# A change to a kernel

A Trainium2 kernel in Tile. Each change is traced through the code before it is run; then its result is given, and at the end why.

## The inputs

From the reference program:

~~~python
D_MODEL = 1024
BATCH = 1
SEQ = 512
DEPTH = 2
BLOCK_Q = 128
EPS = 1e-6
NEG_INF = -1e30
ROPE_THETA = 10000.0
MLA_HEADS = 8
MLA_Q_RANK = 256
MLA_KV_RANK = 128
MLA_NOPE = 64
MLA_ROPE = 32
MLA_QK = MLA_NOPE + MLA_ROPE
MLA_V = 64
SB_HEADS = 8
SB_DIM = 64
SB_WIDTH = SB_HEADS * SB_DIM
FOX_HEADS = 16
FOX_DIM = 64
FOX_WIDTH = FOX_HEADS * FOX_DIM
D_FF = ((8 * D_MODEL // 3 + 255) // 256) * 256
EVEN_IN = MLA_Q_RANK + MLA_KV_RANK + MLA_ROPE + 3 * SB_WIDTH
EVEN_OUT = MLA_HEADS * MLA_V + SB_WIDTH
ODD_IN = 3 * FOX_WIDTH + FOX_HEADS
ODD_OUT = FOX_WIDTH
DEPTH_2 = 1
N_MEM = 256
MLSTM_HEADS = 4
MLSTM_HEAD_DIM = D_MODEL // MLSTM_HEADS
MLSTM_DIM = MLSTM_HEADS * MLSTM_HEAD_DIM
MLSTM_CHUNK = 128
CONV_WIDTH = 4
SGU_GROUPS = 8
SGU_GROUP_DIM = D_MODEL // SGU_GROUPS
SGU_DIM = SGU_GROUPS * SGU_GROUP_DIM
SGU_CHUNK = 128
N_BRANCH = 2
IN_WIDTHS = (2 * MLSTM_DIM, MLSTM_DIM, MLSTM_DIM, MLSTM_HEADS, MLSTM_HEADS, SGU_DIM, SGU_DIM, N_BRANCH * D_MODEL)
def setup_inputs(seed=0):
    out = dict(first_inputs(seed))
    for name, value in second_inputs(seed + 1).items():
        if name != "x":
            out[name + "_2"] = value
    return out
def setup_inputs(seed=0):
    import zlib
    import numpy as np
    out = dict(_drawn_inputs(seed))
    spreads = {}
    factors = {'l0_mla_q_a_norm': 3.482,
     'l0_mla_q_norm': 2.677,
     'l0_mla_k_norm': 2.927,
     'norm_mix_g_2': 4.083,
     'b_gate_2': 8.0,
     'conv_b_2': 35.214,
     'mh_norm_g_2': 8.0,
     'sgu_norm_g_2': 5.923,
     'b_s_2': 5.2,
     'norm_x_g_2': 8.0,
     'norm_mem_g_2': 8.0,
     'norm_moe_g_2': 3.078,
     'b_rg_2': 29.988,
     'b_re_2': 19.912,
     'norm_f_g_2': 7.947}
    for name, (base, spread) in spreads.items():
        noise = np.random.default_rng([zlib.crc32(name.encode()), seed]).standard_normal(out[name].shape)
        drawn = base * np.exp(spread * noise) if base else spread * noise
        out[name] = __import__('jax').numpy.asarray(drawn.astype(out[name].dtype))
    for name, factor in factors.items():
        out[name] = (out[name] * factor).astype(out[name].dtype)
    return out
~~~

## The kernel

This version passes the check below. Parts that the changes do not touch are left out, as marked.

~~~python
from contextlib import ExitStack
import concourse.bass as bass
import concourse.tile as tile
from concourse import mybir
F32 = mybir.dt.float32
F32R = mybir.dt.float32r
BF = mybir.dt.bfloat16
I32 = mybir.dt.int32
U32 = mybir.dt.uint32
AF = mybir.ActivationFunctionType
ALU = mybir.AluOpType
AX = mybir.AxisListType
PSUM = bass.MemoryType.PSUM
D = 1024
# ... lines 15 to 22 left out
class K:
    def __init__(self, ctx, tc, a, o):
# ... lines 25 to 29 left out
        self.tmp = self.wstack.enter_context(tc.tile_pool(name="tmp", bufs=2))
# ... lines 31 to 33 left out
        self.pt = e(tc.tile_pool(name="pt", bufs=2, space=PSUM))
# ... lines 35 to 51 left out
        return self.pa.tile([128, 512], F32, name="at", tag="at")
    def mm(self):
        return self.ps.tile([128, 512], F32, name="mm", tag="mm")
    def tr(self):
        return self.pt.tile([128, 512], F32, name="tr", tag="tr")
# ... lines 57 to 67 left out
        for k0 in range(0, nk, kb):
# ... lines 69 to 92 left out
        for _ in self.ws_steps(*args, **kw):
            pass
    def ws_steps(self, src, nk, C, hT, evac, N=512):
# ... lines 96 to 107 left out
    def ts(self, *args, **kw):
        for _ in self.ts_steps(*args, **kw):
            pass
    def ts_steps(self, src, nk, C, hT, evac, nt=4, first=False, last=False, whole=False, bank=None):
# ... lines 112 to 121 left out
        for size in sizes:
            group = [kk for _ in range(size) for kk in next(pieces)]
            for t in range(nt):
                if group[0][0] == 0:
                    ps[t] = (bank or self.mm)()
                for k, hi, lo in group:
                    ah, al = hT(k)
                    sl = slice(t * 128, (t + 1) * 128)
# ... lines 130 to 135 left out
    def rstd(self, out, ss, n, act=False):
        nc = self.nc
        w = ss.shape[-1]
        P = ss.shape[0]
# ... lines 140 to 142 left out
        tt = nc.vector.tensor_tensor
# ... lines 144 to 157 left out
    def bcast(self, src, n, name, pool=None, tag=None, eng=None, bufs=1):
        t = (pool or self.tmp).tile([128, n], F32, name=name, tag=tag or name, bufs=bufs)
        (eng or self.nc.gpsimd).dma_start(t[:], bass.AP(tensor=src.tensor, offset=src.offset, ap=[[0, 128], [1, n]]))
        return t
    def norm_tile(self, src, gb, n=D, act=True):
        nc = self.nc
        xn = self.tmp.tile([128, D], F32, name="xn", tag="xn")[:, :n]
        ss = self.tmp.tile([128, 1], F32, name="ss", tag="ss", bufs=4)
        nc.scalar.activation(xn, src, AF.Square, accum_out=ss[:])
# ... lines 167 to 173 left out
    def to_T(self, src, nk, hi, lo, t):
        nc = self.nc
        for k0 in range(0, nk, 4):
            m = min(4, nk - k0)
            pt = self.tr()
# ... lines 179 to 188 left out
        with self.tc.high_priority(offset=500):
# ... lines 190 to 193 left out
    def ffn(self, g, wgu, wdn):
        nc = self.nc
        gb = self.bcast(g, D, "gb")
        with self.tc.tile_pool(name="ff", bufs=1) as fp:
            def pair():
                return (fp.tile([128, 512], F32R, name="fhi", tag="fhi", bufs=13),
                        fp.tile([128, 512], F32R, name="flo", tag="flo", bufs=13))
# ... lines 201 to 208 left out
            hT = self.norm_T(gb)
            for (b0, b1) in ((0, 6), (6, 11)):
                hs = []
                for b in range(b0, b1):
# ... lines 213 to 225 left out
                    if b == 0:
                        ps = [self.mm() for _ in range(4)]
                        for t in range(2):
                            sl = slice(t * 256, (t + 1) * 256)
# ... lines 230 to 239 left out
                for half in range(2):
                    def evac2(t, ps):
                        xs = self.x[:, t, half * 512:(half + 1) * 512]
# ... lines 243 to 249 left out
    def attn_steps(self, pool, pairs):
# ... lines 251 to 270 left out
        def turn(s, ps):
            i = s % 4
            out = []
            for h, p in enumerate(ps):
                pt = self.tr()
# ... lines 276 to 366 left out
    def heads_T(self, src, H, w, dst, t):
        nc = self.nc
        for h0 in range(0, H, 4):
            pt = self.tr()
# ... lines 371 to 377 left out
    def even_(self):
        nc, a, tc = self.nc, self.a, self.tc
        ex = tc.tile_pool
        hT = self.norm_T(self.bcast(a["l0_attn_norm"], D, "gb"), act=False)
# ... lines 382 to 392 left out
        with ex(name="e_act", bufs=1) as ea:
# ... lines 394 to 399 left out
            with ex(name="e_pre", bufs=1) as ep:
# ... lines 401 to 430 left out
                for g in range(2):
                    def ev_uq(t, ps):
                        x = ep.tile([128, 4, 96], F32, name="qtm", tag="qtm", bufs=3)
                        sc = ep.tile([128, 4, 96], F32, name="qsc", tag="qsc", bufs=2)
                        ss = ep.tile([128, 4], F32, name="ss4", tag="ss4", bufs=2)
# ... lines 436 to 445 left out
                    def ev_kv(t, ps):
                        x = ep.tile([128, 4, 96], F32, name="ktm", tag="qtm", bufs=3)
                        sc = ep.tile([128, 4, 96], F32, name="ksc", tag="qsc", bufs=2)
                        ss = ep.tile([128, 4], F32, name="ss4", tag="ss4", bufs=2)
# ... lines 450 to 469 left out
            with ex(name="e_at", bufs=1) as ep:
                self.mark("e.attn")
                pairs = [(96, lambda h, pr=pr: mq[:, 2 * pr + h, :], lambda h, pr=pr: mk[:, 2 * pr + h, :],
                          lambda h, b, pr=pr: mv[:, b, (2 * pr + h) * 64:(2 * pr + h + 1) * 64], ohi[:, pr], olo[:, pr]) for pr in range(4)]
                steps = self.attn_steps(ep, pairs)
# ... lines 475 to 486 left out
    def odd(self):
        nc, a, tc = self.nc, self.a, self.tc
        self.table("natural_log_exp_and_others")
        hT = self.norm_T(self.bcast(a["l1_attn_norm"], D, "gb"))
        with tc.tile_pool(name="o_act", bufs=1) as oa:
# ... lines 492 to 507 left out
            def vproj(b, **kw):
                return self.ts_steps(a["w_fv"][b], 8, 512, hT, lambda t, ps: self.copy(t, v[:, t, b * 512:(b + 1) * 512], ps[:]), **kw)
            for _ in vproj(0, first=True):
                pass
            with tc.tile_pool(name="o_f", bufs=1) as of:
# ... lines 513 to 516 left out
                one = of.tile([16, 512], F32, name="fone")
                nc.gpsimd.memset(one[:], 1.0)
                def ev_f(j, ps):
# ... lines 520 to 524 left out
                    nc.vector.tensor_tensor_scan(z[:], one[:], e[:], 0.0, op0=ALU.mult, op1=ALU.add)
                    pt = self.tr()
                    for t in range(4):
                        nc.tensor.transpose(pt[:, t * 16:(t + 1) * 16], z[:, t * 128:(t + 1) * 128], self.ident[:16, :16])
                    p3 = pt[:, :64].rearrange("p (t h) -> p t h", h=16)
                    nc.vector.tensor_copy(dec[:], p3)
                    nc.scalar.mul(ndec[:], p3, -1.0)
                self.ws(a["w_f"], 8, 128, hT, ev_f)
# ... lines 533 to 536 left out
            with tc.tile_pool(name="o_at", bufs=1) as ep:
                qk = {}
                def proj(b):
                    for n in "qk":
                        qk[n, b] = ep.tile([128, 4, 512], F32, name="f" + n, tag="f" + n, bufs=2)
                    def ev(t, ps):
                        x = tm[t % 2]
                        ss = ep.tile([128, 8], F32, name="ss8", tag="ss8", bufs=2)
                        p3 = ps[:].rearrange("p (h d) -> p h d", d=64)
                        nc.scalar.activation(x[:, :, :64], p3, AF.Square)
                        nc.vector.tensor_reduce(out=ss[:], in_=x[:, :, :64], op=ALU.add, axis=AX.X)
                        self.rstd(ss[:], ss[:], 64, True)
                        nc.vector.tensor_tensor(out=x[:, :, :64], in0=p3, in1=ss[:, :, None].to_broadcast([128, 8, 64]), op=ALU.mult)
# ... lines 550 to 552 left out
                        for i, (n, gg) in enumerate((("q", gq), ("k", gk))):
                            pt = self.tr()
                            for h in range(4):
                                nc.tensor.transpose(pt[:66, h * 128:(h + 1) * 128], x[:, 4 * i + h, :], self.ident[:])
                            dst = qk[n, b][:66, :, t * 128:(t + 1) * 128]
                            src = pt[:66, :].rearrange("p (h c) -> p h c", c=128)
                            if (t + i) % 2:
                                nc.vector.tensor_scalar(dst, src, gg[:66], None, op0=ALU.mult)
                            else:
                                nc.scalar.mul(dst, src, gg[:66])
                    return self.ts_steps(a["w_fqk"][b], 8, 512, hT, ev, whole=True)
                def pair(p):
                    b, o = p // 2, p % 4
                    oh, ol = (oh1, ol1) if p < 4 else (oh2, ol2)
                    return (66, lambda h: qk["q", b][:, 2 * (p % 2) + h, :], lambda h: qk["k", b][:, 2 * (p % 2) + h, :],
                            lambda h, kb: v[:, kb, (2 * p + h) * 64:(2 * p + h + 1) * 64], oh[:, o], ol[:, o])
                self.mark("o.proj0")
                for _ in proj(0):
# ... lines 571 to 573 left out
                for s in self.attn_steps(ep, [pair(p) for p in range(8)]):
                    next(fill, None)
                    if s % 4 == 3:
                        next(fill, None)
            self.out_proj(a["l1_w_o"], [oh1[:, k] for k in range(4)] + [oh2[:, k] for k in range(4)], [ol1[:, k] for k in range(4)] + [ol2[:, k] for k in range(4)])
    def mixer(self):
        nc, a, tc = self.nc, self.a, self.tc
        g = nc.gpsimd
        tt = nc.vector.tensor_tensor
        stt = nc.vector.scalar_tensor_tensor
        self.table("natural_log_exp_and_others")
        hT = self.norm_T(self.bcast(a["m_norm_mix"], D, "gb"))
        with tc.tile_pool(name="m_act", bufs=1) as ma:
            qT = ma.tile([128, 4, 8, 128], F32, name="qT")
            kT = ma.tile([128, 4, 8, 128], F32, name="kT", tag="kT")
            v = ma.tile([128, 4, 4, 257], F32, name="va", tag="va")
            vb = ma.tile([128, 4, D], F32, name="vb")
            C = ma.tile([128, 4, 2, 257], F32, name="C", tag="C")
            cols = ma.tile([128, 4, 16], F32, name="cols")
            dcol = ma.tile([128, 16], F32, name="dcol")
            cw = ma.tile([128, 16, 4], F32, name="cw")
            cb = ma.tile([128, 16], F32, name="cb")
            nsel = ma.tile([4, 4, 128], F32, name="nsel")
            G = ma.tile([4, 512], F32, name="G")
            mask_t = ma.tile([128, 128], BF, name="mask_t")
# ... lines 599 to 604 left out
            for blk in range(2):
                self.ts(a["m_w_v"][blk], 8, 512, hT, lambda t, ps: self.copy(t, v[:, t, 2 * blk:2 * blk + 2, :256], ps[:].rearrange("p (h d) -> p h d", d=256)), first=blk == 0)
            with tc.tile_pool(name="m_if", bufs=1) as mi:
# ... lines 608 to 619 left out
                sel = mi.tile([4, 4], F32, name="sel")
# ... lines 621 to 627 left out
                nc.vector.tensor_copy(sel[:], self.ident[:4, :4])
                nc.vector.tensor_scalar(nsel[:], sel[:, :, None].to_broadcast([4, 4, 128]), -1.0, None, op0=ALU.mult)
                def ev_if(j, ps):
# ... lines 631 to 639 left out
                    for c in range(4):
                        sl = slice(c * 128, (c + 1) * 128)
                        e = slice(c * 128 + 127, c * 128 + 128)
                        nc.vector.tensor_tensor_scan(G[:, sl], zero[:, sl], R[0:4, sl], m[:, c:c + 1], op0=ALU.add, op1=ALU.max)
                        tt(out=m[:, c + 1:c + 2], in0=b[:, e], in1=G[:, e], op=ALU.add)
                    for c in range(4):
                        sl = slice(c * 128, (c + 1) * 128)
# ... lines 647 to 649 left out
                        nc.scalar.activation(R[32:36, sl], G[:, sl], AF.Exp, bias=m[:, c:c + 1], scale=-1.0)
                        nc.scalar.activation(R[96:100, sl], R[0:4, sl], AF.Exp, bias=nG[:])
# ... lines 652 to 655 left out
                    tt(out=dd[:], in0=dg[:, 0:1, :].to_broadcast([4, 4, 4]), in1=sel[:, :, None].to_broadcast([4, 4, 4]), op=ALU.mult)
# ... lines 657 to 659 left out
                    pt = self.tr()
                    for c in range(4):
                        nc.tensor.transpose(pt[:, c * 128:(c + 1) * 128], R[:, c * 128:(c + 1) * 128], self.ident[:])
                    nc.scalar.copy(cols[:].rearrange("p c (q h) -> p c q h", h=4), pt[:].rearrange("p (c q h) -> p c q h", q=4, h=32)[:, :, :, :4])
                    nc.vector.tensor_scalar(cols[:, :, 12:16], cols[:, :, 12:16], 0.0625, None, op0=ALU.mult)
                self.ws(a["m_w_if"], 8, 128, hT, ev_if)
# ... lines 666 to 668 left out
            with mw as mp:
                def conv(dst, blk):
                    def ev(j, ps):
                        T = blk * 4 + j
                        f = T % 8
                        ac = mp.tile([128, 512], F32, name="ac", tag="ac", bufs=2)
# ... lines 675 to 677 left out
                        th = mp.tile([128, 512], F32, name="th", tag="th", bufs=2)
                        nc.scalar.activation(th[:], ac[:], AF.Tanh)
                        stt(dst[:, :, f, :], th[:].rearrange("p (c t) -> p c t", t=128), 1.0, ac[:].rearrange("p (c t) -> p c t", t=128), op0=ALU.add, op1=ALU.mult)
                    self.ws(a["m_w_qk"][blk], 8, 512, hT, ev)
# ... lines 682 to 684 left out
                mhg = self.bcast(a["m_mh_norm"], D, "gb2", mp)
                nc.vector.tensor_scalar(mhg[:], mhg[:], 0.25, None, op0=ALU.mult)
                for c in range(4):
                    num = mp.tile([128, 4, 257], F32, name="num", tag="num", bufs=1)
                    ss = mp.tile([128, 4], F32, name="mss", tag="mss", bufs=2)
                    for h in range(4):
# ... lines 691 to 693 left out
                        E = mp.tile([128, 128], F32, name="E", tag="E", bufs=3)
                        nc.scalar.activation(E[:], pe[:, :128], AF.Exp, bias=cols[:, c, h:h + 1])
# ... lines 696 to 701 left out
                        if c:
# ... lines 703 to 705 left out
                            nc.scalar.mul(num[:, h, :], pq[:, :257], cols[:, c, 4 + h:5 + h])
# ... lines 707 to 709 left out
                        if c < 3:
# ... lines 711 to 713 left out
                            kw = mp.tile([128, 256], F32, name="kw", tag="kw", bufs=2)
                            nc.scalar.mul(kw[:], pk[:, :256], cols[:, c, 12 + h:13 + h])
# ... lines 716 to 722 left out
                        sq = mp.tile([128, 256], F32, name="msq", tag="kw", bufs=2)
                        nc.scalar.activation(sq[:], num[:, h, :256], AF.Square, accum_out=ss[:, h:h + 1])
                    r = mp.tile([128, 4], F32, name="mr", tag="mr", bufs=2)
                    r2 = mp.tile([128, 4], F32, name="mr2", tag="mr2", bufs=2)
                    den = num[:, :, 256]
                    stt(r[:], den, -1.0, den, op0=ALU.mult, op1=ALU.max)
                    tt(out=r[:], in0=r[:], in1=cols[:, c, 8:12], op=ALU.max)
                    nc.vector.reciprocal(r[:], r[:])
                    tt(out=r2[:], in0=r[:], in1=r[:], op=ALU.mult)
                    tt(out=ss[:], in0=ss[:], in1=r2[:], op=ALU.mult)
                    self.rstd(r2[:], ss[:], 256)
# ... lines 734 to 737 left out
                def gelu2(x, ps, th):
                    nc.scalar.copy(x, ps)
                    nc.scalar.activation(th, ps, AF.Square)
# ... lines 741 to 745 left out
                for blk in range(2):
                    def ev_sv(t, ps):
                        th = mp.tile([128, 512], F32, name="th", tag="th", bufs=2)
                        gelu2(vb[:, t, blk * 512:(blk + 1) * 512], ps[:], th[:])
                    self.ts(a["m_w_sv"][blk], 8, 512, hT, ev_sv)
                self.mark("m.sgu")
                sgg = self.bcast(a["m_sgu_norm"], D, "gb")
                for t in range(4):
                    xs = vb[:, t, :]
                    sc = self.tmp.tile([128, D], F32, name="xn", tag="xn")
                    s1 = mp.tile([128, 1], F32, name="sgs", tag="sgs", bufs=2)
                    s2 = mp.tile([128, 1], F32, name="sgr", tag="sgr", bufs=2)
                    nc.scalar.activation(sc[:], xs, AF.Square, scale=0.5, accum_out=s1[:])
                    self.rstd(s2[:], s1[:], D)
                    nc.vector.tensor_scalar(s2[:], s2[:], 0.5, None, op0=ALU.mult)
                    stt(xs, xs, s2[:], sgg[:], op0=ALU.mult, op1=ALU.mult)
                wsT = mp.tile([128, 8, 128], F32, name="wsT", tag="num", bufs=1)
                bs = ma.tile([128, 8], F32, name="bsT")
# ... lines 764 to 766 left out
                mk = mp.tile([128, 128], F32, name="keep", tag="E", bufs=3)
                nc.vector.tensor_scalar(mk[:], self.jp[:], 0.0, None, op0=ALU.is_ge)
                g.tensor_tensor(out=wsT[:], in0=wsT[:], in1=mk[:, None, :].to_broadcast([128, 8, 128]), op=ALU.mult)
# ... lines 770 to 775 left out
                for blk in range(2):
                    def ev_u(t, ps):
                        th = mp.tile([128, 512], F32, name="th", tag="th", bufs=2)
                        x = mp.tile([128, 512], F32, name="ux", tag="ac", bufs=2)
# ... lines 780 to 782 left out
                    self.ts(a["m_w_u"][blk], 8, 512, hT, ev_u)
                def gate(w, dst, bias, after=None):
                    for blk in range(2):
                        if bias is not None:
                            gb = self.bcast(bias[blk * 512:(blk + 1) * 512], 512, *(("gb2", mp) if blk else ("gb",)))
                        def ev(t, ps):
                            th = mp.tile([128, 512], F32, name="th", tag="th", bufs=2)
# ... lines 790 to 798 left out
                        self.ts(w[blk], 8, 512, hT, ev, last=after is not None)
# ... lines 800 to 804 left out
                for blk, old in enumerate(("kT", "va")):
                    yT[blk] = ma.tile([128, 2, 4, 512], F32R, name=f"yT{blk}", tag=old)
# ... lines 807 to 811 left out
            self.cross_mem(ma.tile([128, 2, D], F32, name="mem", tag="C"))
            self.out_proj(a["m_w_out"], *[[yT[k // 4][:, i, k % 4] for k in range(8)] for i in range(2)])
    def cross_mem(self, mem):
# ... lines 815 to 821 left out
        gm = self.bcast(a["x_norm_mem"], D, "gb2", xm)
# ... lines 823 to 825 left out
    def cross(self, n1, n2, n3):
        nc, a, tc = self.nc, self.a, self.tc
        tt = nc.vector.tensor_tensor
        with tc.tile_pool(name="x_act", bufs=1) as xa:
            kT = xa.tile([128, 8, 256], F32, name="xkT")
            v = xa.tile([128, 2, D], F32, name="xv")
# ... lines 832 to 835 left out
            for b in range(2):
                self.ts(a["x_w_v"][b], 8, 512, mT, lambda t, ps: self.copy(t, v[:, t, b * 512:(b + 1) * 512], ps[:]), nt=2)
# ... lines 838 to 844 left out
            hT = self.norm_T(self.bcast(a["x_norm_x"], D, "gb"))
            for b in range(2):
                self.ws(a["x_w_q"][b], 8, 512, hT, lambda j, ps: self.copy(j, qT[:, 4 * b + j, :], ps[:]))
            ohi, olo = self.new_T()
            self.mark("x.attn")
            def logits(s):
# ... lines 851 to 857 left out
                p = xa.tile([128, 256], F32, name="xp", tag="xp", bufs=5)
                l = xa.tile([128, 1], F32, name="xl", tag="xl", bufs=4)
                nc.scalar.activation(p[:], ps[:, :256], AF.Exp, bias=nm[:], scale=0.0625, accum_out=l[:])
# ... lines 861 to 863 left out
            def values(s, p):
# ... lines 865 to 867 left out
                pt = self.tr()
                for m in range(2):
                    nc.tensor.transpose(pt[:, m * 128:(m + 1) * 128], p[:, m * 128:(m + 1) * 128], self.ident[:])
                pT = xa.tile([128, 256], F32, name="xpT", tag="xp", bufs=5)
                self.copy(i, pT[:], pt[:, :256])
# ... lines 873 to 880 left out
            for s in range(16):
                if s < 15:
                    p.append(logits(s + 1))
# ... lines 884 to 886 left out
    def piece(self):
# ... lines 888 to 896 left out
        t = pool.tile([128, 2, D], F32, name="ring", tag="ring", bufs=n)
# ... lines 898 to 900 left out
        self.pieces.append(t)
    def expert_regs(self, j):
        sl = lambda b: self.regs[0:1, b:b + 16][:, bass.ds(j, 1)]
        sp = [mybir.EngineType.SP]
        return (self.nc.values_load(sl(1), engines=sp, min_val=0, max_val=15),
                self.nc.values_load(sl(17), engines=sp, min_val=0, max_val=1))
# ... lines 907 to 915 left out
    def ring(self, n, name, **kw):
        self.rings.append((n, self.ctx.enter_context(self.tc.tile_pool(name=name, bufs=1, **kw))))
        for i in range(n):
            self.piece()
    def moe(self, out):
        nc, a, tc = self.nc, self.a, self.tc
        g = nc.gpsimd
        tt = nc.vector.tensor_tensor
        stt = nc.vector.scalar_tensor_tensor
        ts = nc.vector.tensor_scalar
        red = nc.vector.tensor_reduce
        e = self.ctx.enter_context
        T, E = 64, 32
        ma = e(tc.tile_pool(name="moe_a", bufs=1, side="right"))
        code = ma.tile([128, 4, E], F32, name="code")
        gate = ma.tile([128, 4, E // 2, 3], F32, name="gate")
        ohb = ma.tile([128, 16, E + 1], BF, name="ohb")
        regs = ma.tile([128, 49], I32, name="regs")
        self.regs = regs
        tot = ma.tile([128, E], F32, name="tot")
        cap = ma.tile([128, E], F32, name="cap")
        second = ma.tile([128, E // 2], F32, name="second")
        gc = ma.tile([128, 8], F32, name="gc")
        io = ma.tile([128, 128], F32, name="io")
        rowi = ma.tile([128, 1], F32, name="rowi")
        g.iota(rowi[:], pattern=[[0, 1]], base=0, channel_multiplier=1, allow_small_or_imprecise_dtypes=True)
        slot = ma.tile([128, 4, E], F32, name="slot")
        g.iota(io[:], pattern=[[1, 128]], base=1, channel_multiplier=0, allow_small_or_imprecise_dtypes=True)
# ... lines 944 to 950 stand in the diff
                    for t in ts_:
                        for i in range(2):
                            pe.matmul(ps[:, k * 256:(k + 1) * 256], hs[t][i][:, ks], sel(t), start=t + i == 0 and not (flat and k), stop=t + i == 4, skip_group_check=flat)
            first = []
            if early:
                for k0 in (0, 2):
                    first.append(self.at())
                    rows(first[-1], k0, (0, 1), True)
                yield xe
            for k0 in range(0, 8, 2):
                if first:
                    ps = first.pop(0)
                    rows(ps, k0, (2, 3), True)
# ... lines 964 to 975 stand in the diff
                return mr.tile(shape, dt, name=name)
            bias = self.bcast(a["e_b"], 36, "e_bias", mr)
            wr = T_([128, 8, 36], "wr")
            nc.gpsimd.dma_start(wr[:], a["e_w_r"])
            L = T_([128, 4, 36], "L")
            rs = T_([128, 4], "rs")
            sb = T_([128, 128], "strict_b", BF)
            ob = T_([128, 128], "ones_b", BF)
            nc.vector.tensor_scalar(sb[:], self.jp[:], 0.0, None, op0=ALU.is_gt)
            g.memset(ob[:], 1.0)
            desc = T_([128, E], "desc")
# ... lines 987 to 995 stand in the diff
                    pt = self.tr()
# ... lines 997 to 1003 stand in the diff
                    nc.tensor.matmul(ps[:, :36], hT[:, k, :], wr[:, k, :], start=k == 0, stop=k == 7)
                stt(L[:, t, :], ps[:, :36], rs[:, t:t + 1], bias[:], op0=ALU.mult, op1=ALU.add)
            self.wstack.close()
            hx = e(tc.tile_pool(name="moe_h", bufs=1, reuse_waits="tile"))
            xp = e(tc.tile_pool(name="moe_x", bufs=1, reuse_waits="tile"))
            hs = [[hx.tile([128, D], F32R, name=f"h{n}{t}") for n in "hl"] for t in range(4)]
            for t in range(4):
                xt, (hh, hl) = self.x[:, t, :], hs[t]
                nc.scalar.copy(hh[:], xt)
                g.tensor_tensor(out=hl[:], in0=xt, in1=hh[:].bitcast(F32), op=ALU.subtract)
            self.ring(self.n3, "ring3")
            def bc(t, n):
                return t[:, :, None].to_broadcast([128, t.shape[1], n])
            def first_max(v, n, r, m, q, j):
# ... lines 1018 to 1021 left out
                tt(out=q[:, r], in0=desc[:, None, :n].to_broadcast([128, r.stop - r.start, n]), in1=bc(j[:, r], n), op=ALU.is_equal)
# ... lines 1023 to 1026 left out
            def choose(r):
                first_max(L[:, r, 0:4], 4, r, gm, og, jx)
                ts(pen[:, r], og[:, r], 2e30, -1e30, op0=ALU.mult, op1=ALU.add)
                for t in range(r.start, r.stop):
                    tt(out=em[:, t].rearrange("p (g j) -> p g j", j=8), in0=L[:, t, 4:36].rearrange("p (g j) -> p g j", j=8), in1=pen[:, t, :, None].to_broadcast([128, 4, 8]), op=ALU.min)
                first_max(em[:, r], E, r, v1, o1, jx)
                stt(em[:, r], o1[:, r], -2e30, em[:, r], op0=ALU.mult, op1=ALU.add)
                first_max(em[:, r], E, r, v2, o2, jx)
# ... lines 1035 to 1041 stand in the diff
                    pr = self.mm()
                    for t in range(r.start, r.stop):
                        for u in range(t + 1):
                            pe.matmul(pr[:, t * E:(t + 1) * E], (sb if u == t else ob)[:], cb[:, u, :], start=u == 0, stop=u == t)
                    stt(code[:, r], pr[:, r.start * E:r.stop * E].rearrange("p (t e) -> p t e", e=E), 1.0, cnt[:, r], op0=ALU.add, op1=ALU.mult)
                    for t in range(r.start, r.stop):
                        tt(out=sel[:, t].rearrange("p a (b s) -> p (a b) s", s=T), in0=code[:, t, :4][:, :, None].to_broadcast([128, 4, T]), in1=io[:, None, :T].to_broadcast([128, 4, T]), op=ALU.is_equal)
                    xe = next(steps)
# ... lines 1050 to 1059 left out
            ts(dn[:], e2[:], 1.0, None, op0=ALU.add)
# ... lines 1061 to 1074 left out
        mp = e(tc.tile_pool(name="moe_w", bufs=1, side="right", reuse_waits="tile"))
        self.mp, self.xp = mp, xp
        def hidden(pg, pu, gs, r):
            sg = mp.tile([128, 512], F32, name="sg", tag="sgm", bufs=1)
            nc.scalar.activation(sg[:], pg[:], AF.Silu, scale=r)
            stt(sg[:], sg[:], gs, pu[:], op0=ALU.mult, op1=ALU.mult)
            return sg
        def turn(sg):
            pt = self.mm()
            for f in range(4):
                pe.transpose(pt[:, f * 128:(f + 1) * 128], sg[:, f * 128:(f + 1) * 128], self.ident[:])
            hT = mp.tile([128, 4, 128], F32, name="hT", tag="hT", bufs=1)
            nc.scalar.copy(hT[:].rearrange("p f s -> p (f s)"), pt[:])
            return hT
        def scatter(sel, cols, n):
# ... lines 1090 to 1096 stand in the diff
                pe.matmul(pc[:, :n], sel(t).bitcast(F32), cols(t), start=t == 0, stop=t == 3)
            gs = mp.tile([128, 3], F32, name="gs", tag="gs", bufs=2)
# ... lines 1099 to 1105 stand in the diff
            for i, (yh, yl) in enumerate(ys, i0):
                sl = slice(i * 512, (i + 1) * 512)
                for t in range(4):
                    ps = self.tr()
                    s_ = sT[:, t * 128:(t + 1) * 128]
                    pe.matmul(ps[:], s_, yh[:], start=True, stop=False)
                    pe.matmul(ps[:], s_, yl[:], start=False, stop=True)
                    xs = self.x[:, t, sl]
                    tt(out=xs, in0=xs, in1=ps[:], op=ALU.add)
                    yield
        def block_rows(j):
            oh = mp.tile([128, E + 1], F32, name="oh_j", tag="oh_j", bufs=1)
            nc.vector.tensor_copy(oh[:, None, :], ohb[:, bass.ds(j, 1), :])
            pr_ = mp.tile([128, 4, E], F32, name="pr_j", tag="pr_j", bufs=1)
            cj = mp.tile([128, 4], F32, name="c_j", tag="c_j", bufs=1)
            gj = mp.tile([128, 4, 2], F32, name="g_j", tag="g_j", bufs=1)
            o3 = oh[:, None, :E].to_broadcast([128, 4, E])
            tt(out=pr_[:], in0=code[:], in1=o3, op=ALU.mult)
            red(out=cj[:], in_=pr_[:], op=ALU.add, axis=AX.X)
            ts(cj[:], cj[:], oh[:, E:E + 1], None, op0=ALU.subtract)
            for t in range(4):
                tt(out=pr_[:, t].rearrange("p (a b) -> p a b", b=2), in0=gate[:, t, :, 0:2], in1=oh[:, :E].rearrange("p (a b) -> p a b", b=2), op=ALU.mult)
            red(out=gj[:, :, 0], in_=pr_[:], op=ALU.add, axis=AX.X)
# ... lines 1129 to 1137 stand in the diff
                    pe.matmul(ps[:], sel[:, t, :], hs[t][0][:, sl], start=t == 0, stop=False)
                    pe.matmul(ps[:], sel[:, t, :], hs[t][1][:, sl], start=False, stop=t == 3)
                self.copy(i, xs[:], ps[:])
                pt = self.tr()
# ... lines 1142 to 1148 stand in the diff
            pg, pu = self.mm(), self.mm()
            for k in range(0, 8, 2):
# ... lines 1151 to 1157 stand in the diff
            for i in range(2):
                py = self.mm()
                w = weights(4 + i)[:].rearrange("p a (b c) -> p (a b) c", c=512)
                for f in range(4):
                    pe.matmul(py[:], hT[:, f, :], w[:, f], start=f == 0, stop=f == 3)
                ys.append(split_y(i, py))
            return sT, ys
# ... lines 1165 to 1171 stand in the diff
            stt(few[:, 0], to2[:, :, 1], 64.0, few[:, 0], op0=ALU.is_gt, op1=ALU.mult)
            nc.vector.memset(few[:, 0, :2], 0.0)
            ts(c2[:, :, 0], few[:, 0], -1.0, 64.0, op0=ALU.mult, op1=ALU.add)
            ts(c2[:, :, 1], few[:, 0], 64.0, None, op0=ALU.add)
            ts(regs[:, 33:49], few[:, 0], 1 / 32, None, op0=ALU.mult)
            ts(few[:, 1], rowi[:].to_broadcast([128, h]), 32.0, 1 / 32, op0=ALU.is_lt, op1=ALU.mult)
            tt(out=second[:], in0=few[:, 0], in1=few[:, 1], op=ALU.mult)
            stt(second[:], rowi[:].to_broadcast([128, h]), 64.0, second[:], op0=ALU.is_ge, op1=ALU.add)
            tt(out=w[:], in0=code[:], in1=cap[:, None, :].to_broadcast([128, 4, E]), op=ALU.is_le)
            tt(out=slot[:], in0=code[:], in1=w[:], op=ALU.mult)
            s1, s2 = (slot[:].rearrange("p t (a b) -> p t a b", b=2)[:, :, :, i] for i in range(2))
            w2 = w[:, :, :h]
            stt(w2, s1, 1.0, few[:, 0:1].to_broadcast([128, 4, h]), op0=ALU.is_ge, op1=ALU.mult)
            tt(out=s1, in0=s1, in1=w2, op=ALU.add)
            ts(w2, s2, 1.0, 64.0, op0=ALU.is_ge, op1=ALU.mult)
            ts(w[:, :, h:], s2, 64.0, -128.0, op0=ALU.is_gt, op1=ALU.mult)
# ... lines 1188 to 1195 stand in the diff
            for i in (1, 2, 3):
                stt(nb, cum, 128.0 * i, nb, op0=ALU.is_gt, op1=ALU.add)
            nc.vector.tensor_tensor_scan(cum, one, nb, 0.0, op0=ALU.mult, op1=ALU.add)
            j16 = io[:, :16, None].to_broadcast([128, 16, E])
            tt(out=q, in0=cum[:, None, :].to_broadcast([128, 16, E]), in1=j16, op=ALU.is_lt)
            red(out=ej, in_=q, op=ALU.add, axis=AX.X)
            ts(ej, ej, float(E - 1), 1.0, op0=ALU.min, op1=ALU.add)
            tt(out=ohb[:, :, :E], in0=io[:, None, :E].to_broadcast([128, 16, E]), in1=ej[:, :, None].to_broadcast([128, 16, E]), op=ALU.is_equal)
            tt(out=nb, in0=cum, in1=nb, op=ALU.subtract)
            tt(out=q, in0=ohb[:, :, :E], in1=nb[:, None, :].to_broadcast([128, 16, E]), op=ALU.mult)
            red(out=bj, in_=q, op=ALU.add, axis=AX.X)
            tt(out=q, in0=ohb[:, :, :E], in1=cap[:, None, :].to_broadcast([128, 16, E]), op=ALU.mult)
            red(out=cj, in_=q, op=ALU.add, axis=AX.X)
            tt(out=bj, in0=io[:, :16], in1=bj, op=ALU.subtract)
            stt(cj, bj, 128.0, cj, op0=ALU.mult, op1=ALU.add)
            ts(ohb[:, :, E], cj, -128.0, None, op0=ALU.add)
            nc.vector.tensor_copy(regs[:, 0:1], cum[:, E - 1:E])
            ts(regs[:, 1:17], ej, -1.0, None, op0=ALU.add)
            ts(regs[:, 17:33], regs[:, 1:17], 1, None, op0=ALU.bitwise_and)
            ts(regs[:, 1:17], regs[:, 1:17], 1, None, op0=ALU.logical_shift_right)
        def take():
            w = self.pieces.pop(0)
            return w
        def quad(Q):
            sel = ma.tile([128, 4, 2, 128], F32R, name="sel", tag="sel", bufs=1)
            for t in range(4):
                for p in range(2):
                    c0 = 4 * Q + 2 * p
                    ts(sel[:, t, p], io[:], slot[:, t, c0:c0 + 1], None, op0=ALU.is_equal)
                    stt(sel[:, t, p], io[:], slot[:, t, c0 + 1:c0 + 2], sel[:, t, p].bitcast(F32), op0=ALU.is_equal, op1=ALU.add)
            return sel, gather(lambda t: sel[:, t].rearrange("p a s -> p (a s)"))
        def pair(P, sel):
            sT, gs = scatter(lambda t: sel[:, t, P % 2], lambda t: gate[:, t, P, :], 3)
            if P < 2:
                nc.vector.tensor_copy(gs[T:, 0:1], gs[T:, 1:2])
            else:
                ts(gs[:, 1:2], gs[:, 1:2], gs[:, 0:1], second[:, P:P + 1], op0=ALU.subtract, op1=ALU.mult)
                tt(out=gs[:, 0:1], in0=gs[:, 0:1], in1=gs[:, 1:2], op=ALU.add)
            return sT, gs
        def parts(P):
            if P < 2:
# ... lines 1237 to 1252 stand in the diff
            with tc.For_i(0, n_over, 1) as j:
                reg = self.expert_regs(j)
                def dynamic(r):
                    self.load_one(ws[r % 2], reg, r)
                    return ws[r % 2]
                self.finish(combine(*block(block_rows(j), dynamic)))
        for P in range(16):
            Q, pr = P // 2, P % 2
            if P == 15:
                self.final(out)
            self.mark(f"moe{Q}.{pr}")
            runs = parts(P)
            pg, pu = self.mm(), self.mm()
            for k in range(8):
                next(last, None)
# ... lines 1268 to 1293 stand in the diff
                for f0 in (0, 2):
                    w = take()[:].rearrange("p f (h c) -> p f h c", c=512)
                    for f in range(2):
                        for s0, n, h in runs:
                            pe.matmul(py[s0:s0 + n, :], hT[:, f0 + f, s0:s0 + n], w[:, f, h], start=f0 + f == 0, stop=f0 + f == 3)
                    self.piece()
                ys.append(split_y(i, py))
                if P == 15:
                    self.finish(combine(sT, ys[i:], i), i)
# ... lines 1303 to 1310 stand in the diff
        n, pool = self.rings[0]
        return pool.tile([128, 2, D], F32, name="ring", tag="ring", bufs=n)
    def final(self, out):
        nc, mp = self.nc, self.mp
# ... lines 1315 to 1321 stand in the diff
        nc, ss = self.nc, self.o_ss
        for n, _ in enumerate(steps):
            i, t = i0 + n // 4, n % 4
            sl = slice(i * 512, (i + 1) * 512)
# ... lines 1326 to 1332 stand in the diff
            self.rstd(rs[:], rs[:], D)
            for t in range(4):
                o = self.o_rows[t]
                if t == 1:
                    nc.scalar.mul(o, o, rs[:, t:t + 1])
                else:
                    nc.vector.tensor_scalar(o, o, rs[:, t:t + 1], None, op0=ALU.mult)
                (nc.sync if t % 2 else nc.scalar).dma_start(self.o_out[t], o)
    def out_proj(self, w, hi, lo):
        self.mark("out_proj")
        for half in range(2):
            def ev(t, ps):
                xs = self.x[:, t, half * 512:(half + 1) * 512]
                self.nc.vector.tensor_tensor(out=xs, in0=xs, in1=ps[:], op=ALU.add)
            self.ts(w[half], 8, 512, lambda k: (hi[k], lo[k]), ev, last=half == 1)
# ... lines 1348 to 1354 left out
def pack(i):
# ... lines 1356 to 1401 left out
    w["norm_f"] = np.ascontiguousarray(i["norm_f_g_2"])
# ... lines 1403 to 1415 left out
def build(ctx, tc, a, out):
    k = K(ctx, tc, a, out)
    nc = tc.nc
    x3 = a["x"][0].rearrange("(t p) d -> p t d", p=128)
    for t in range(4):
        nc.sync.dma_start(k.x[:, t, :], x3[:, t, :])
    k.even()
    k.ffn(a["l0_ffn_norm"], a["l0_w_gu"], a["l0_w_dn"])
    k.odd()
    k.ffn(a["l1_ffn_norm"], a["l1_w_gu"], a["l1_w_dn"])
    k.mixer()
    k.cross(7, 1, 6)
    k.moe(out)
def kernel(**inputs):
    import numpy as np
    import concourse.bacc as bacc
    from concourse.bass_utils import run_bass_kernel_spmd
    arrays = pack({n: np.asarray(v) for n, v in inputs.items()})
    nc = bacc.Bacc("TRN2", target_bir_lowering=False, num_devices=1)
    a = {n: nc.dram_tensor(n, v.shape, mybir.dt.from_np(v.dtype), kind="ExternalInput").ap() for n, v in arrays.items()}
    out = nc.dram_tensor("out", (1, S, D), F32, kind="ExternalOutput").ap()
    with tile.TileContext(nc) as tc, ExitStack() as ctx:
        build(ctx, tc, a, out)
    r = run_bass_kernel_spmd(nc, [arrays], core_ids=[0])
    return r.results[0]["out"]
~~~

## The check

Each version is built for the chip and then run in the instruction-level simulator with its race detector on. The run must end, and the outputs must be finite and agree with the reference within bounds. A version can fail by a data race, a semaphore race, a deadlock, NaN or inf, wrong values, a read of memory that it has not written, or a refusal by the build. The simulator fills memory that was never written with NaN and refuses most reads of bytes that still belong to an earlier tile. Tile gives a tile its slot at its first write; tiles of one tag take their slots in the order in which the code first writes them, while other ready work may be reordered; a deadlock over slots is found when the kernel is built.

## Change 1, to the kernel above

~~~diff
--- before.py
+++ after.py
@@ -944,7 +944,7 @@
         nc.gpsimd.dma_start(gc[:], a["e_norm_c"])
         pe = Pinned(nc.tensor, tc)
         def gather(sel, early=False):
-            xe = xp.tile([128, 8, 256], F32, name="xe", tag="xe", bufs=2)
+            xe = []
             def rows(ps, k0, ts_, flat=False):
                 for k in range(2):
                     ks = slice((k0 + k) * 128, (k0 + k + 1) * 128)
@@ -964,12 +964,13 @@
                 else:
                     ps = self.at()
                     rows(ps, k0, range(4))
+                xe.append(xp.tile([128, 2, 256], F32, name="xe", tag="xe", bufs=4))
                 for k in range(2):
                     o, col = ps[:, k * 256:(k + 1) * 256], gc[:, k0 + k:k0 + k + 1]
                     if k0 % 4:
-                        ts(xe[:, k0 + k, :], o, col, None, op0=ALU.mult)
+                        ts(xe[-1][:, k, :], o, col, None, op0=ALU.mult)
                     else:
-                        nc.scalar.mul(xe[:, k0 + k, :], o, col)
+                        nc.scalar.mul(xe[-1][:, k, :], o, col)
                 yield xe
         with tc.tile_pool(name="moe_r", bufs=1, side="right") as mr:
             def T_(shape, name, dt=F32):
@@ -987,9 +988,9 @@
             ts(desc[:], io[:, :E], -1.0, E + 1.0, op0=ALU.mult, op1=ALU.add)
             tt(out=wr[:], in0=wr[:], in1=gc[:, :, None].to_broadcast([128, 8, 36]), op=ALU.mult)
             self.tmp = mr
+            sel = ma.tile([128, 4, 2, 128], F32R, name="sel", tag="sel", bufs=1)
             for t in range(4):
                 xt = self.x[:, t, :]
-                sc = mr.tile([128, D], F32, name="rsc", tag="rsc", bufs=1)
                 ss = mr.tile([128, 1], F32, name="ss", tag="ss", bufs=4)
                 hT = mr.tile([128, 8, 128], F32, name="rhT", tag="rhT", bufs=2)
                 for k0 in (0, 4):
@@ -997,7 +998,7 @@
                     for k in range(4):
                         nc.tensor.transpose(pt[:, k * 128:(k + 1) * 128], xt[:, (k0 + k) * 128:(k0 + k + 1) * 128], self.ident[:])
                     self.copy(k0 // 4 if t < 2 else 0, hT[:, k0:k0 + 4, :], pt[:].rearrange("p (k c) -> p k c", c=128))
-                nc.scalar.activation(sc[:], xt, AF.Square, accum_out=ss[:])
+                nc.scalar.activation(sel[:].rearrange("p t a s -> p (t a s)"), xt, AF.Square, accum_out=ss[:])
                 self.rstd(rs[:, t:t + 1], ss[:], D, True)
                 ps = self.at()
                 for k in range(8):
@@ -1035,7 +1036,6 @@
                 tt(out=cb[:, r], in0=o1[:, r], in1=o2[:, r], op=ALU.add)
                 tt(out=cnt[:, r], in0=o1[:, r], in1=o2[:, r], op=ALU.add)
             with tc.high_priority(offset=200):
-                sel = ma.tile([128, 4, 2, 128], F32R, name="sel", tag="sel", bufs=1)
                 steps = gather(lambda t: sel[:, t].rearrange("p a s -> p (a s)"), True)
                 for r in (slice(0, 2), slice(2, 4)):
                     choose(r)
@@ -1090,7 +1090,7 @@
             pt = self.tr()
             for t in range(4):
                 pe.transpose(pt[:, t * 128:(t + 1) * 128], sel(t).bitcast(F32), self.ident[:])
-            sT = mp.tile([128, 512], F32R, name="sT", tag="sT", bufs=3)
+            sT = mp.tile([128, 512], F32R, name="sT", tag="sT", bufs=2)
             nc.scalar.copy(sT[:], pt[:])
             pc = self.tr()
             for t in range(4):
@@ -1099,7 +1099,7 @@
             nc.vector.tensor_copy(gs[:, :n], pc[:, :n])
             return sT, gs
         def split_y(i, py):
-            y = [mp.tile([128, 512], F32R, name=f"y{n}{i}", tag=f"y{n}{i}", bufs=1) for n in "hl"]
+            y = [mp.tile([128, 512], F32R, name=f"y{n}{i}", tag=f"y{n}" if i == 0 else t, bufs=1) for n, t in (("h", "hT"), ("l", "sgm"))]
             self.split_out(py[:], y[0][:], y[1][:])
             return y
         def combine(sT, ys, i0=0):
@@ -1129,9 +1129,9 @@
             nc.vector.tensor_copy(gj[:, :, 1], gate[:, :, 0, 2])
             sel = ma.tile([128, 4, 128], F32R, name="sel_j", tag="sel", bufs=1)
             tt(out=sel[:], in0=cj[:, :, None].to_broadcast([128, 4, 128]), in1=io[:, None, :].to_broadcast([128, 4, 128]), op=ALU.is_equal)
-            xe = xp.tile([128, 8, 128], F32, name="xe_j", tag="xe", bufs=2)
+            xe = []
             for i in range(2):
-                xs = mp.tile([128, 512], F32, name="xs_j", tag=("yh0", "yl0")[i], bufs=1)
+                xs = mp.tile([128, 512], F32, name="xs_j", tag=("yh", "yl")[i], bufs=1)
                 ps = self.at()
                 sl = slice(i * 512, (i + 1) * 512)
                 for t in range(4):
@@ -1142,7 +1142,8 @@
                 for k in range(4):
                     pe.transpose(pt[:, k * 128:(k + 1) * 128], xs[:, k * 128:(k + 1) * 128], self.ident[:])
                 k4 = slice(4 * i, 4 * i + 4)
-                tt(out=xe[:, k4, :], in0=pt[:].rearrange("p (k s) -> p k s", s=128), in1=gc[:, k4, None].to_broadcast([128, 4, 128]), op=ALU.mult)
+                xe.append(xp.tile([128, 4, 128], F32, name="xe_j", tag="xe", bufs=4))
+                tt(out=xe[i][:], in0=pt[:].rearrange("p (k s) -> p k s", s=128), in1=gc[:, k4, None].to_broadcast([128, 4, 128]), op=ALU.mult)
             return (xe,) + scatter(lambda t: sel[:, t, :], lambda t: gj[:, t, :], 2)
         def block(rows, weights):
             xe, sT, gs = rows
@@ -1151,7 +1152,7 @@
                 w = weights(k // 2)
                 for kk in range(2):
                     for o, c in ((pg, 0), (pu, 512)):
-                        pe.matmul(o[:], xe[:, k + kk, :], w[:, kk, c:c + 512], start=k + kk == 0, stop=k + kk == 7)
+                        pe.matmul(o[:], xe[k // 4][:, k % 4 + kk, :], w[:, kk, c:c + 512], start=k + kk == 0, stop=k + kk == 7)
             sg = hidden(pg, pu, gs[:, 0:1], gs[:, 1:2])
             hT = turn(sg)
             ys = []
@@ -1165,7 +1166,7 @@
         def split():
             h = E // 2
             w = mp.tile([128, 4, E], F32, name="sp_w", tag="sgm", bufs=1)
-            few = mp.tile([128, 2, h], F32, name="sp_q", tag="sT", bufs=3)
+            few = mp.tile([128, 2, h], F32, name="sp_q", tag="sT", bufs=2)
             to2 = tot[:].rearrange("p (a b) -> p a b", b=2)
             c2 = cap[:].rearrange("p (a b) -> p a b", b=2)
             ts(few[:, 0], to2[:, :, 0], 32.0, 32.0, op0=ALU.is_le, op1=ALU.mult)
@@ -1188,8 +1189,9 @@
             tt(out=s2, in0=s2, in1=w2, op=ALU.add)
             tt(out=s2, in0=s2, in1=w[:, :, h:], op=ALU.add)
         def further():
-            tmp = xp.tile([128, 21, E], F32, name="ov", tag="xe", bufs=2)
-            q, nb, cum, one, ej, bj, cj = tmp[:, :16], tmp[:, 16], tmp[:, 17], tmp[:, 18], tmp[:, 19, :16], tmp[:, 19, 16:], tmp[:, 20, :16]
+            q = mp.tile([128, 16, E], F32, name="ov_q", tag="sT", bufs=2)[:]
+            tmp = mp.tile([128, 5, E], F32, name="ov", tag="pr_j", bufs=1)[:]
+            nb, cum, one, ej, bj, cj = tmp[:, 0], tmp[:, 1], tmp[:, 2], tmp[:, 3, :16], tmp[:, 3, 16:], tmp[:, 4, :16]
             g.memset(one, 1.0)
             tt(out=cum, in0=tot[:], in1=cap[:], op=ALU.subtract)
             ts(nb, cum, 0.0, None, op0=ALU.is_gt)
@@ -1237,16 +1239,7 @@
                 return [(0, T, slice(0, 1)), (T, T, slice(1, 2))]
             x = nc.values_load(regs[0:1, 33 + P:34 + P], engines=[mybir.EngineType.PE], min_val=0, max_val=1)
             return [(0, 32, bass.ds(x, 1)), (32, 32, slice(0, 1)), (64, 64, slice(1, 2))]
-        cols, nxt, last = {}, {}, iter(())
-        def advance(n):
-            for _ in range(n):
-                nxt["xe"] = next(nxt["steps"])
-        def begin(Q):
-            nxt["Q"] = Q
-            nxt["sel"], nxt["steps"] = quad(Q)
-        def columns():
-            for P in (2 * nxt["Q"], 2 * nxt["Q"] + 1):
-                cols[P] = pair(P, nxt["sel"])
+        last = iter(())
         def over():
             ws = [self.place() for _ in range(2)]
             n_over = nc.values_load(regs[0:1, 0:1], min_val=0, max_val=15)
@@ -1268,26 +1261,25 @@
                 w = take()
                 for o, c in ((pg, 0), (pu, 512)):
                     for s0, n, h in runs:
-                        pe.matmul(o[s0:s0 + n, :], xe[:, k, 128 * pr + s0:128 * pr + s0 + n], w[:, h, c:c + 512], start=k == 0, stop=k == 7)
+                        pe.matmul(o[s0:s0 + n, :], xe[k // 2][:, k % 2, 128 * pr + s0:128 * pr + s0 + n], w[:, h, c:c + 512], start=k == 0, stop=k == 7)
                 self.piece()
-                if P == 0 and k in (0, 2, 4):
-                    next(steps)
+                if not pr and k in (0, 2, 4):
+                    next(steps, None)
                 if P == 0 and k == 6:
-                    cols[0] = pair(0, sel)
-            sT, gs = cols.pop(P)
+                    cols = pair(0, sel)
+            sT, gs = cols
             sg = hidden(pg, pu, gs[:, 0:1], gs[:, 2:3])
-            n = 0 if P == 0 else 2 if P == 1 else 1 if Q < 7 else 0
-            if pr == 0 and 0 < Q < 7:
-                begin(Q + 1)
-            advance(n)
+            if pr and Q < 7:
+                xe = next(steps)
             hT = turn(sg)
-            advance(n)
+            if pr and Q < 7:
+                next(steps)
+            if P < 15:
+                cols = pair(P + 1, sel)
             if P == 0:
-                cols[1] = pair(1, sel)
                 split()
-                begin(1)
-            if n and pr:
-                columns()
+            if not pr and Q < 7:
+                sel, steps = quad(Q + 1)
             ys = []
             for i in range(2):
                 py = self.mm()
@@ -1303,8 +1295,6 @@
             last = combine(sT, ys)
             if P == 1:
                 further()
-            if pr and Q < 7:
-                xe = nxt["xe"]
         self.mark("moe.over")
         over()
     def place(self):
@@ -1315,7 +1305,7 @@
         rows = [self.place(), self.place()]
         self.o_rows = [rows[t // 2][:, t % 2] for t in range(4)]
         self.o_out = out[0].rearrange("(t p) d -> t p d", p=128)
-        self.o_gb = self.bcast(self.a["norm_f"], D, "fgb", self.xp, "xe", bufs=2)
+        self.o_gb = [self.bcast(self.a["norm_f"][i * 512:(i + 1) * 512], 512, "fgb", self.xp, "xe", bufs=4) for i in range(2)]
         self.o_ss = mp.tile([128, 2, 4], F32, name="fss")
         self.tmp = mp
     def finish(self, steps, i0=0):
@@ -1326,7 +1316,7 @@
             xs = self.x[:, t, sl]
             scr = self.mp.tile([128, 512], F32, name="fscr", tag="sgm", bufs=1)
             nc.scalar.activation(scr[:], xs, AF.Square, accum_out=ss[:, i, t:t + 1])
-            nc.gpsimd.tensor_tensor(out=self.o_rows[t][:, sl], in0=xs, in1=self.o_gb[:, sl], op=ALU.mult)
+            nc.gpsimd.tensor_tensor(out=self.o_rows[t][:, sl], in0=xs, in1=self.o_gb[i][:], op=ALU.mult)
         if i == 1:
             rs = self.mp.tile([128, 4], F32, name="frs", tag="frs", bufs=1)
             nc.vector.tensor_tensor(out=rs[:], in0=ss[:, 0], in1=ss[:, 1], op=ALU.add)
~~~

### Trace

1. The diff in order.
- `gather`: `xe` becomes a list of four [128,2,256] F32 tiles (2 KiB per partition), tag "xe", bufs=4, one per yield.
- Router: `sel` is allocated before the row loop; the `rsc` scratch goes, and the Square activation writes `sel` instead.
- `scatter`: tag "sT" drops from bufs=3 to 2.
- `split_y`: for i=0 the tags are "yh"/"yl"; for i=1 they are "hT"/"sgm", all bufs=1.
- `block_rows`: two [128,4,128] `xe_j` tiles; `xs_j` retagged "yh"/"yl".
- `block`: indexes `xe[k // 4][:, k % 4 + kk, :]`.
- `split`: `few` in tag "sT", bufs=2; `sp_w` stays in "sgm".
- `further`: `ov_q` in "sT", `ov` in "pr_j".
- Main loop: the `nxt`/`cols` bookkeeping is replaced by direct `steps`, `pair(P + 1, sel)`, `split()`, `quad(Q + 1)`.
- `final`/`finish`: `fgb` becomes two 512-wide tiles in tag "xe".

2. The generator counts. For Q=0, `early` gives one yield before the data and then four with data. The router's `xe = next(steps)` runs for two row ranges, so xe[0] exists afterwards. At P=0, `next(steps, None)` at k=0, 2, 4 makes xe[1], xe[2], xe[3]. The matmuls at k=2, 4, 6 read `xe[k // 2]`, each made by the step two trips earlier. For Q=1, P=1 runs two nexts (xe[0], xe[1]); P=2 runs xe[2] at k=0 and xe[3] at k=2, and at k=4 the default absorbs the end. xe[2] is first read at k=4. Every index has its tile by then.

3. Are four "xe" slots enough? At P=1 the k loop finishes Q0's reads before `xe = next(steps)`, so Q1's tiles follow released ones. At P=15 `final` asks for two more while Q7's four are live. These wait for xe[0] and xe[1], released after the P=15 matmuls k=0..3, and those do not read `fgb`. In `over`, two `fgb` and two `xe_j` make four. The count holds.

4. `sel` as Square scratch: [128,4,2,128] is 1024 elements, equal to D. The later tensor_tensor writes overwrite the tile before `rows` reads it, and they are ordered by the same-tile dependency. The printed part shows the write to `sel` for both row ranges.

5. Tag "sT", two slots, first writes in code order. P=0, k=6: `cols = pair(0, sel)` writes sT0 (slot 0). After `turn`, `cols = pair(P + 1, sel)` writes sT1 (slot 1). Then `split()` writes `few` at `ts(few[:, 0], to2[:, :, 0], 32.0, ...)`, a third tile. Which of the first two is free by then? sT0 is read by `last = combine(sT, ys)` of P=0, whose bodies run through `next(last, None)` in P=1's k loop. sT1 is read by P=1's combine, in P=2. So `few` needs the end of combine(P=0), meaning all eight steps: `s_ = sT[:, t * 128:(t + 1) * 128]` is used for i=0 and i=1.

6. Does that delay alone lock up? Reordering could let the P=1 k loop go ahead: `parts(1)` takes the `P < 2` return, which needs no `regs` from `split`, and the matmuls read `xe` of Q0. The gather for Q1 starts only after that loop. On these lines a late `few` would be tolerable, so the question moves to what combine(P=0) itself reads.

7. combine(P=0) at i=1 reads `yl[:]` of `split_y(1, py)`, which now has tag "sgm", bufs=1. The code order of first writes in "sgm":
- sg of P=0, in `hidden`, released after the transposes in `turn`;
- `sp_w` in `split()`, first written at `tt(out=w[:], in0=code[:], in1=cap[...], op=ALU.is_le)`;
- yl1 of P=0, in the `for i in range(2)` loop, which stands after `split()`.

So yl1 must wait for the release of `sp_w`, whose last use is `tt(out=s2, in0=s2, in1=w[:, :, h:], op=ALU.add)` at the end of `split`.

8. When can `sp_w` be written? Its input `cap` is set by `ts(c2[:, :, 0], few[:, 0], -1.0, 64.0, ...)` and its `c2[:, :, 1]` partner, c2 being a view of `cap`. Both read `few`. Following the chain:
- `few` needs sT0 (or sT1) released;
- sT0's release needs combine(P=0), i=1, t=3;
- that matmul needs yl1 of P=0 written;
- yl1 needs the single "sgm" slot, after `sp_w` is released;
- `sp_w` needs `cap`, and `cap` needs `few`.

The chain closes on itself.

9. Is there an escape? sT1 is freed only by combine(P=1). Its yl1 also stands after sp_w in "sgm", and its `hT` waits in tag "hT" for yh1 of P=0, which combine(P=0) also reads. yl1 cannot overtake `sp_w`, since tiles of one tag are first written in code order. Reordering other work does not help: every link is a data dependency or a slot wait. In the old version `few` took a third "sT" slot and yl1 had its own tag, so both slot links are new.

10. Remaining places. `finish` writes `fscr` in "sgm" while yl1 of P=15 is still to be read by t=1..3. Those matmuls and their adds do not depend on `fscr`, so they can go first and release it. `over` has the same form. `further` puts `ov_q` (16*32*4 = 2048 bytes) in an "sT" slot of 2048; `ov` makes "pr_j" 640 bytes. Net space falls, with "xe" going from 16 KiB to 8 KiB.

11. Weighing: the "xe" slots and generator counts hold, and the `fscr` wait resolves by reordering. The cycle `few` → sT0 → combine(P=0) → yl1 → `sp_w` → `cap` → `few` exists at P=0 on every schedule. A slot deadlock is found while the kernel is built, before any value could be wrong. The forecast is a deadlock.

Verdict before the run: it deadlocks (chance of passing: 4 in 100).

### Result

The version deadlocked.

~~~text
DeadlockException: Deadlock detected!
Tile sp_q_15883 (needed by I-15884, InstTensorScalarPtr from kernel.py::1172) is waiting for a slot of tag 'sT' of pool 'moe_w' (bufs=2); all of that tag's slots are held by sT_15841, sT_15872.
Tile ring_16002 (needed by I-16003, InstDMACopy from kernel.py::900) is waiting for a slot of tag 'ring' (without tag= or offset=, a tile's tag is its name) of pool 'ring1' (bufs=7); all of that tag's slots are held by ring_15770, ring_15796, ring_15802, ring_15828, ring_15834, ring_15982, ring_15992.
Tile ring_16111 (needed by I-16112, InstDMACopy from kernel.py::900) is waiting for a slot of tag 'ring' (without tag= or offset=, a tile's tag is its name) of pool 'ring2' (bufs=1); all of that tag's slots are held by ring_15855.
Tile ring_16122 (needed by I-16123, InstDMACopy from kernel.py::900) is waiting for a slot of tag 'ring' (without tag= or offset=, a tile's tag is its name) of pool 'ring3' (bufs=6); all of that tag's slots are held by ring_15923, ring_15929, ring_15940, ring_15946, ring_15962, ring_15972.
If the tiles on a line above must be live at the same time, raise bufs= for their tag or give some of them another tag.
  line 1427, in kernel: with tile.TileContext(nc) as tc, ExitStack() as ctx:
~~~

## Trying a fix

Steps 5 to 8 hold the fault: sp_q_15883 is `few`, and sT_15841 and sT_15872 are the tiles of `pair(0, sel)` and `pair(P + 1, sel)` at P=0. The `ring` lines likely follow from it. Tag "pr_j" has its single slot free there, so `few` belongs in it.

~~~diff
--- before.py
+++ after.py
@@ -1167,5 +1167,5 @@
             h = E // 2
             w = mp.tile([128, 4, E], F32, name="sp_w", tag="sgm", bufs=1)
-            few = mp.tile([128, 2, h], F32, name="sp_q", tag="sT", bufs=2)
+            few = mp.tile([128, 2, h], F32, name="sp_q", tag="pr_j", bufs=1)
             to2 = tot[:].rearrange("p (a b) -> p a b", b=2)
             c2 = cap[:].rearrange("p (a b) -> p a b", b=2)
~~~

`few` no longer waits for a combine, so `sp_w` is written and released before yl1 takes "sgm". Its 128 bytes fit the 640 of "pr_j", and `ov` follows after `split` ends. The remaining risk is `ov_q` in "sT": it waits for combine(P=1) in the k loop of P=2, while `parts(2)` reads columns of `regs` that `further` does not write. That order closes if those accesses count as disjoint. Chance of passing: 80 in 100.

The patched version passed the check.

The run confirms that the build now orders `few`, `sp_w` and yl1, and that `ov_q` can stay in "sT" although it waits for combine(P=1). It does not show how the `ring` waits arose, and the patched version was not run on a chip. The patch cures the fault for the check. It gives up no part of the change: `ov` now follows `few` in "pr_j", but it already needed `cap` from `split`.

## Why change 1 failed

The deciding rule, from the check's description, is that a slot is given at first write and tiles of one tag are first written in code order, so a tile whose slot waits on its own result can never be placed. In the first kernel `few` stood in "sT" and `sp_w` in "sgm" too. "sT" with bufs=3 and the low tile's own tag "yl1" protected them.

On a chip. The build stops while the instructions are being ordered, so no program exists and nothing reaches a chip.

The trace in hindsight. The deciding steps 5, 7 and 8 hold: step 5 recounted the two "sT" slots, and steps 7 and 8 closed the chain through "sgm". The message confirms the first link. The "sgm" link is read from the code, because the message lists no waiter on that tag. The ring waits were not foreseen. Step 6's point that a late `few` alone could be tolerated was not run. Step 10's points on `fscr` and on `ov_q` in "sT" were not settled by the failing build; the patched version keeps both and passed.

To carry over. When a change lowers a tag's bufs or puts further tiles into a tag, list the first writes of each tag in code order, and follow each waiter through the release of the slot it needs and the data that the release depends on, looking for a return to the waiter.
